# A change to a kernel

A Trainium2 kernel in raw Bass. Each change is traced through the code before it is run; then its result is given, and at the end why.

## The inputs

From the reference program:

~~~python
D_MODEL = 1024
BATCH = 1
SEQ = 512
DEPTH = 1
CHUNK = 64
LOOKBACK_CHUNKS = 8
Q_BLOCK = 128
HEAD_DIM = 64
N_HEADS_A = 8
N_HEADS_B = 8
WIDTH_A = N_HEADS_A * HEAD_DIM
WIDTH_B = N_HEADS_B * HEAD_DIM
REL_CLIP = 128
N_IN = 3 * WIDTH_A + 3 * WIDTH_B + N_HEADS_B + 2 * D_MODEL
_SPLITS = list(np.cumsum([WIDTH_A, WIDTH_A, WIDTH_A, WIDTH_B, WIDTH_B, WIDTH_B,
                          N_HEADS_B, D_MODEL])[:].astype(int))
N_EXPERTS = 64
TOP_K = 8
N_GROUPS = 8
TOPK_GROUPS = 4
EXPERT_FF = 256
SHARED_FF = 256
ROUTED_SCALE = 2.5
EXPERT_BLOCK = 256
EPS = 1e-6
NEG_INF = -1e30
kernel_name = "hybrid_chunked_fox_moe_adaln_trunk"
_drawn_inputs = setup_inputs
def setup_inputs(seed: int = 0) -> dict:
    key = jax.random.key(seed)
    ks = jax.random.split(key, 24)
    f32 = jnp.float32
    def nrm(k, shape, scale):
        return jax.random.normal(k, shape, f32) * scale
    L, D = DEPTH, D_MODEL
    return {
        "x": nrm(ks[0], (BATCH, SEQ, D), 1.0),
        "c": nrm(ks[1], (BATCH, D), 1.0),
        "ada_w": nrm(ks[2], (L, D, 6 * D), 0.5 * D ** -0.5),
        "ada_b": nrm(ks[3], (L, 6 * D), 0.02),
        "mix_norm_g": 1.0 + nrm(ks[4], (L, D), 0.05),
        "w_in": nrm(ks[5], (L, D, N_IN), D ** -0.5),
        "b_fgate": jax.random.uniform(ks[6], (L, N_HEADS_B), f32, 1.0, 4.0),
        "qn_a": 1.0 + nrm(ks[7], (L, HEAD_DIM), 0.05),
        "kn_a": 1.0 + nrm(ks[8], (L, HEAD_DIM), 0.05),
        "qn_b": 1.0 + nrm(ks[9], (L, HEAD_DIM), 0.05),
        "kn_b": 1.0 + nrm(ks[10], (L, HEAD_DIM), 0.05),
        "rel_bias": nrm(ks[11], (L, N_HEADS_A, 2 * REL_CLIP + 1), 0.5),
        "w_proj_a": nrm(ks[12], (L, WIDTH_A, D), WIDTH_A ** -0.5),
        "w_proj_b": nrm(ks[13], (L, WIDTH_B, D), WIDTH_B ** -0.5),
        "w_out": nrm(ks[14], (L, D, D), D ** -0.5),
        "ffn_norm_g": 1.0 + nrm(ks[15], (L, D), 0.05),
        "w_router": nrm(ks[16], (L, D, N_EXPERTS), D ** -0.5),
        "router_bias": nrm(ks[17], (L, N_EXPERTS), 0.01),
        "w_gate_e": nrm(ks[18], (L, N_EXPERTS, D, EXPERT_FF), D ** -0.5),
        "w_up_e": nrm(ks[19], (L, N_EXPERTS, D, EXPERT_FF), D ** -0.5),
        "w_down_e": nrm(ks[20], (L, N_EXPERTS, EXPERT_FF, D), EXPERT_FF ** -0.5),
        "w_gate_s": nrm(ks[21], (L, D, SHARED_FF), D ** -0.5),
        "w_up_s": nrm(ks[22], (L, D, SHARED_FF), D ** -0.5),
        "w_down_s": nrm(ks[23], (L, SHARED_FF, D), SHARED_FF ** -0.5),
    }
def setup_inputs(seed=0):
    import zlib
    import numpy as np
    out = dict(_drawn_inputs(seed))
    spreads = {}
    factors = {'mix_norm_g': 3.594,
     'qn_a': 7.682,
     'kn_a': 8.0,
     'qn_b': 7.954,
     'kn_b': 6.779,
     'rel_bias': 2.778}
    for name, (base, spread) in spreads.items():
        noise = np.random.default_rng([zlib.crc32(name.encode()), seed]).standard_normal(out[name].shape)
        drawn = base * np.exp(spread * noise) if base else spread * noise
        out[name] = __import__('jax').numpy.asarray(drawn.astype(out[name].dtype))
    for name, factor in factors.items():
        out[name] = (out[name] * factor).astype(out[name].dtype)
    return out
~~~

## The kernel

This version passes the check below. Parts that the changes do not touch are left out, as marked.

~~~python
import contextlib
import numpy as np
import concourse.bass as bass
from concourse import mybir
P = 128
D = 1024
S = 512
DH = 64
HA = 8
NH = 16
NT = S // P
KD = D // P
E = 64
# ... lines 14 to 26 left out
NRING = 5
NFULL = 30
SECOND = (2, 3, 4, 5, 6)
NMAIN = E + len(SECOND)
NEXT = 44
NBLK = NMAIN + NEXT
# ... lines 33 to 35 left out
def block_order():
# ... lines 37 to 40 left out
    for at, cols in enumerate(full):
        rest.append(cols)
# ... lines 43 to 46 left out
COLS = block_order()
NM = len(COLS)
LOADS = [c for cols in COLS for c in cols if c < E]
def expert_column(c):
    return c if c < E else SECOND[c - E]
USES = [[LOADS.index(expert_column(c)) for c in cols] for cols in COLS]
LAST = [max(n for n, qs in enumerate(USES) if q in qs) for q in range(E)]
COPIES = [sum(len(cols) for cols in COLS[:n]) for n in range(NM + 1)]
PAIRS = [COPIES[n] - n for n in range(NM + 1)]
def sum_order():
    into, singles = [], 0
    for n, cols in enumerate(COLS):
        if len(cols) == 2:
            into.append((0, 1))
        elif n >= NM - TAIL:
# ... lines 62 to 67 left out
def sums_before(a, n):
    return sum(a in into for into in INTO[:n]) + (a == 0 and n > NM - TAIL)
# ... lines 70 to 74 left out
C_TOK2, C_M, C_E, C_LOW, C_SC, C_NEG1 = 640, 648, 692, 693, 757, 765
C_CJ, C_CAP, C_LT, C_BR, C_BC = 893, 893 + NMAIN, 957 + NMAIN, 1021 + NMAIN, 1085 + NMAIN
C_N = 1086 + NMAIN
def constants():
# ... lines 79 to 89 left out
    c[:, C_M:C_M + NEXT] = np.arange(NEXT)[None]
    c[:, C_E:C_E + 1] = p
# ... lines 92 to 95 left out
    c[:, C_CJ:C_CJ + NMAIN] = np.concatenate([column, SECOND])[None]
# ... lines 97 to 107 left out
def build(nc, a):
# ... lines 109 to 111 left out
    with st:
        def sb(name, shape, dt=f32):
            return st.enter_context(nc.sbuf_tensor(name, shape, dt))
        def sem(name):
            return st.enter_context(nc.semaphore(name))
        h2_dram = nc.dram_tensor("h2_rows", (S, D), f32).ap()
        sum_dram = nc.dram_tensor("second_sum", (S, D), f32).ap()
        ext_dram = nc.dram_tensor("bias_rows", (P, HA, EXT), f32).ap()
        cst = sb("cst", [P, C_N])
        R_XM = sb("R_XM", [P, 8192])
        R_HT = sb("R_HT", [P, 4096])
        R_Z = sb("R_Z", [P, 12288])
        R_G = sb("R_G", [P, 8192])
        R_WT = sb("R_WT", [P, 12800])
        R_S = sb("R_S", [P, 3616])
        R_A = sb("R_A", [P, 1024])
        R_W, R_T = R_WT[:, 0:8192], R_WT[:, 8192:12800]
        X = R_XM[:, 0:4096].rearrange("p (t n) -> p t n", t=NT)
        MOD = R_XM[:, 4096:8192].rearrange("p (r n) -> p r n", r=4)
        HT = R_HT[:, :].rearrange("p (k s) -> p k s", k=KD)
        Z = R_Z[:, :].rearrange("p (r t n) -> p r t n", r=3, t=NT)
        G = R_G[:, :].rearrange("p (r t n) -> p r t n", r=2, t=NT)
        WR = R_W[:, :].rearrange("p (b k n) -> p b k n", b=2, k=KD)
        AD = R_T[:, 0:4096].rearrange("p (b k n) -> p b k n", b=2, k=KD)
        AF = [R_Z[:, 2048 * u:2048 * (u + 1)].rearrange("p (k n) -> p k n", k=KD) for u in range(6)]\
# ... lines 137 to 142 left out
        GN = R_G[:, 0:1024]
        QKT = R_HT[0:DA, 0:2048].rearrange("p (b r s) -> p b r s", b=2, r=2)
        PTS = R_HT[:, 2048:3328]
        TB = R_A[:, :].rearrange("p (b s) -> p b s", b=2)
        T4 = R_T[:, :].rearrange("p (h s) -> p h s", h=9)
        PB = R_S[:, 0:2560].rearrange("p (b s) -> p b s", b=2)
        QS = R_S[:, 2560:3616].rearrange("p (b r t d) -> p b r t d", b=2, r=2, t=NT)
        YT = R_T[:, 0:4096].rearrange("p (k s) -> p k s", k=KD)
        WPA = R_W[:, 0:4096].rearrange("p (k n) -> p k n", k=4)
        WPB = R_W[:, 4096:8192].rearrange("p (k n) -> p k n", k=4)
        MT = HT
# ... lines 154 to 160 stand in the diff
        RX = R_HT[:, 0:NBLK * 10].bitcast(bf16).rearrange("p (j t c) -> p j t c", j=NBLK, t=NT)
        PM = R_HT[:, 1400:1400 + 4 * NBLK].rearrange("p (j t) -> p j t", j=NBLK)
        def tab(at):
            return R_HT[:, at:at + 256].rearrange("p (t e) -> p t e", t=NT)
        SC, BI, MB, RP, SEL, WT, Q1 = (tab(1856 + 256 * n) for n in range(7))
        M8 = R_A[:, 512:768].rearrange("p (g v) -> p g v", g=32)
        GT = R_HT[:, 3392:3648].rearrange("p (t g u) -> p t g u", t=NT, g=NG)
# ... lines 168 to 174 stand in the diff
        XT = R_G[:, 2048:4096].rearrange("p (b k s) -> p b k s", b=2, k=KD)
        SIL = R_G[:, 4096:4608].rearrange("p (b n) -> p b n", b=2)
        AR = R_G[:, 4608:5120].rearrange("p (b n) -> p b n", b=2)
        AT = R_G[:, 5120:5632].rearrange("p (b k s) -> p b k s", b=2, k=2)
        OB = R_G[:, 5632:7680].rearrange("p (b n) -> p b n", b=2)
        AH = R_S[:, 0:512].bitcast(bf16).rearrange("p (b t s) -> p b t s", b=2, t=NT)
# ... lines 181 to 188 left out
        TABS = R_G[:, 1024:1024 + HA * NTAB].rearrange("p (h n) -> p h n", h=HA)
        EXTS = R_G[:, 4096:4096 + HA * EXT].rearrange("p (h n) -> p h n", h=HA)
# ... lines 191 to 199 left out
        OH = sb("OH", [E, 2, NBLK])
        RK = sb("RK", [E, 3, E])
        etab = sb("etab_sb", [1, NBLK], i32)
        nover = sb("nover", [1, 1], i32)
        slx = sb("slx", [P, 8, 4])
        slc = sb("slc", [P, NCOL])
        wres = R_S[:, 3072:3072 + 4 * NBLK].rearrange("p (j t) -> p j t", j=NBLK)
# ... lines 207 to 209 left out
        PS = st.enter_context(nc.psum_tensor("PS", [P, 8, 512], f32))
        ident = cst[:, C_ID:C_ID + P]
        ones = cst[:, C_ONE:C_ONE + P]
        s_cst, s_rows, s_gn, s_qkg, s_small, s_tab = map(sem, (
            "cst_loaded", "rows_loaded", "gain_loaded", "qk_gains_loaded", "small_loaded", "table_loaded"))
        s_id = sem("identity_loaded")
        s_x = [sem(f"x_loaded{t}") for t in range(NT)]
        s_af = [sem(f"first_ada_loaded{u}") for u in range(8)]
        s_rx = sem("x_reciprocals_ready")
        s_rowst, s_ada1, s_mcol, s_hm, s_hma = map(sem, (
            "rows_turned", "first_ada_done", "mod_columns_ready", "h_ready_dve", "h_ready_act"))
        s_modb, s_wf, s_ext, s_extw, s_t4, s_t4c, s_t4f = map(sem, (
            "mod_bias_loaded", "wf_loaded", "ext_built", "ext_written", "bias_tiles_loaded", "causal_loaded",
            "far_bias_filled"))
        s_ada = [sem(f"ada_loaded{b}") for b in range(2)]
        s_w = [sem(f"w_in_loaded{b}") for b in range(2)]
        s_cact, s_acc, s_ones, s_madd, s_mod2 = map(sem, (
            "c_act_ready", "ada_sums_ready", "ada_spread", "mod_added", "mod2_ready"))
        s_ssx, s_hrow, s_xpose, s_ht = map(sem, ("x_root_ready", "h_row_ready", "h_transposed", "ht_ready"))
        s_f, s_e, s_lf, s_cum, s_cumr = map(sem, ("f_done", "softplus_part", "log_f_ready", "cum_done", "cum_ready"))
        s_proj, s_zfree, s_ss, s_root, s_norm = map(sem, (
            "proj_done", "proj_evacuated", "qk_squares_ready", "qk_roots_ready", "qk_normed"))
        s_t4m, s_stage, s_tb, s_tq, s_qkev, s_s, s_sred, s_nmx, s_exp = map(sem, (
            "bias_masked", "qk_staged", "bias_staged", "qk_transposed", "qkt_ready", "scores_done",
            "scores_taken", "negmax_ready", "probs_ready"))
        s_pt, s_ptd, s_pta, s_pv, s_y = map(sem, (
            "probs_transposed", "pt_ready_dve", "pt_ready_act", "pv_done", "y_ready"))
        s_yt, s_yted, s_ytea, s_wp, s_u, s_m, s_mt, s_mte, s_wo, s_o, s_x2 = map(sem, (
            "y_transposed", "yt_ready_dve", "yt_ready_act", "w_proj_loaded", "u_done", "m_ready",
            "m_transposed", "mt_ready", "w_out_loaded", "out_done", "x2_ready"))
        s_ss2, s_h2, s_h2t, s_h2te, s_ws, s_rt, s_sct, s_sc = map(sem, (
            "x2_root_ready", "h2_row_ready", "h2_transposed", "h2t_ready", "shared_loaded",
            "router_done", "router_scores_ready", "router_scores_turned"))
        s_hb = [sem(f"h2_written{b}") for b in range(2)]
        s_sgu, s_ssil, s_sact, s_sat, s_sate, s_sdn, s_sx = map(sem, (
            "shared_gu_done", "shared_silu_ready", "shared_act_ready", "shared_at_done",
            "shared_at_ready", "shared_down_done", "shared_added"))
        s_sel, s_pos, s_q1, s_ob, s_oend, s_oh1, s_tr, s_trd, s_xm, s_tabs = map(sem, (
            "selected", "positions_done", "slots_ready", "over_counts_ready", "over_ends_done",
            "over_onehot_ready", "tables_transposed", "tables_ready_t", "ext_tables_done", "tables_ready"))
        s_rxc = sem("token_columns_ready")
        s_w12 = sem("weight_parts_added")
        s_xgi = sem("gather_buffers_set")
        s_wgu = [sem(f"gate_up_loaded{n}") for n in range(NRING)]
        s_wd = [sem(f"down_loaded{n}") for n in range(NRING)]
        s_slc, s_high = sem("slot_columns_copied"), sem("upper_tokens_ready")
        s_gat = [sem(f"gathered{b}") for b in range(2)]
        s_sum = [sem(f"added_to_sum{n}") for n in range(2)]
        s_ah, s_ohd, s_sl, s_xt, s_xtd, s_xta, s_gu, s_silu, s_act, s_at, s_ate, s_dn, s_oe, s_ri = map(sem, (
# ... lines 259 to 265 stand in the diff
        def need(eng, s, value):
            if isinstance(value, int) and value <= 0:
                return
            eng.wait_ge(s, value)
        def overflow_blocks(eng, nblk, body):
            with eng.Fori(0, OVER_GROUPS) as g:
                with eng.If(2 * OVER_PAIRS * g + NM < nblk):
                    with eng.Fori(0, OVER_PAIRS) as q:
                        for b in range(2):
                            i = OVER_PAIRS * g + q + NM // 2
                            with eng.If(2 * i + b < nblk):
# ... lines 277 to 279 left out
        def columns(j):
            return COLS[j] if isinstance(j, int) and j < NM else (j + (NMAIN - NM),)
        def weights(i, j, b):
            if isinstance(j, int) and j < NM:
                return [(q % NRING, q // NRING + 1) for q in USES[j]]
            return [(b, i + (E // NRING + 2 - NM // 2))]
        def rows(j):
            return NARROW if isinstance(j, int) and j < NM and NWIDE <= COLS[j][0] < NFULL else P
        def pairs(j):
            return PAIRS[j] if isinstance(j, int) and j <= NM else PAIRS[NM]
        def copies(j):
            return j + pairs(j)
        def sums(n, j):
            if isinstance(j, int) and j <= NM:
                return 16 * sums_before(n, j)
            return 16 * (j + (sums_before(0, NM) - NM))
# ... lines 296 to 330 left out
        def _(sp):
# ... lines 332 to 334 left out
            sp.dma_start(cst[:, 0:P], a["consts"][:, 0:P]).then_inc(s_id, 16)
# ... lines 336 to 349 left out
            for t in range(NT):
                sp.dma_start(X[:, t, :], a["x"][P * t:P * (t + 1), :]).then_inc(s_x[t], 16)
            sp.dma_start(cst[:, P:C_N], a["consts"][:, P:C_N]).then_inc(s_cst, 16)
# ... lines 353 to 360 left out
            for n, at in enumerate((3 * D, 4 * D, 2 * D, 5 * D)):
                sp.dma_start(MOD[:, n, :], a["ada_b"][at:at + D].rearrange("(o d) -> o d", o=1)
# ... lines 363 to 380 left out
            sp.wait_ge(s_proj, 36)
            sp.dma_start(WPA, a["w_proj_a"].rearrange("(k p) n -> p k n", p=P)).then_inc(s_wp, 16)
            sp.wait_ge(s_proj, 40)
            sp.dma_start(WPB, a["w_proj_b"].rearrange("(k p) n -> p k n", p=P)).then_inc(s_wp, 16)
            sp.wait_ge(s_yt, 8)
            sp.dma_start(WO, a["w_out"].rearrange("(k p) n -> p k n", p=P)).then_inc(s_wo, 16)
            sp.wait_ge(s_u, 8)
# ... lines 388 to 394 stand in the diff
                sp.dma_start(a["out"][P * t:P * (t + 1), :], X[:, t, :]).then_inc(s_out, 16)
            def load_gate_up(n, e):
                sp.dma_start(WX[n][:, 0:2048], a["w_gate_e"][bass.ds(e, 1)].rearrange(
                    "o (p k) n -> p (o k n)", p=P)).then_inc(s_wgu[n], 16)
                sp.dma_start(WX[n][:, 2048:4096], a["w_up_e"][bass.ds(e, 1)].rearrange(
                    "o (p k) n -> p (o k n)", p=P)).then_inc(s_wgu[n], 16)
            def load_down(n, e):
                sp.dma_start(WX[n][:, 4096:6144], a["w_down_e"][bass.ds(e, 1)].rearrange(
                    "o (p k) n -> p (o k n)", p=P)).then_inc(s_wd[n], 16)
            def expert(c):
                return sp.value_load(etab[0:1, bass.ds(c, 1)], min_val=0, max_val=E - 1)
            sp.wait_ge(s_o, 8)
# ... lines 407 to 432 stand in the diff
                sp.wait_ge(s_gu, j - 1)
                load_gate_up(b, e)
                sp.wait_ge(s_dn, 2 * (j - 1))
                load_down(b, e)
            overflow_blocks(sp, nblk, load_overflow)
        @block.gpsimd
        def _(pool):
# ... lines 440 to 478 left out
            pool.tensor_copy(RX[:, :, :, 0:2], bc(cst[:, C_TOK2:C_TOK2 + 8].rearrange(
                "p (t c) -> p t c", t=NT).unsqueeze(1), [P, NBLK, NT, 2])).then_inc(s_rxc, 1)
# ... lines 481 to 495 left out
            def add_rows(n, index, part):
                pool.indirect_dma_start(
                    out=sum_dram if n else a["out"],
                    out_offset=bass.IndirectOffsetOnAxis(ap=index[0:part.shape[0], 0:1], axis=0),
                    in_=part, in_offset=None, compute_op=ALU.add,
                    bounds_check=S - 1, oob_is_err=False).then_inc(s_sum[n], 16)
            def scatter(i, b):
# ... lines 503 to 505 left out
                into = INTO[j] if isinstance(j, int) and j < NM else (0,)
                for n in into:
                    need(pool, s_sum[n], sums(n, j) + (16 if isinstance(j, int) and j == NM - TAIL else 0))
# ... lines 509 to 512 left out
                    add_rows(0, ridx[b], OB[0:P // 2, b, :])
                    add_rows(1, rhigh[b], OB[P // 2:P, b, :])
            def join_sums():
                pool.wait_ge(s_sum[1], sums(1, NM))
                pool.wait_ge(s_sum[0], sums(0, NM - TAIL))
                pool.dma_start(a["out"], sum_dram, accum_op=ALU.add, max_dma_last_dim=4 * D).then_inc(s_sum[0], 16)
            for j in range(4):
# ... lines 520 to 526 stand in the diff
                    join_sums()
                scatter(j // 2, j % 2)
            def move_overflow(i, b):
                gather(2 * i + b + 4, b)
                scatter(i, b)
            overflow_blocks(pool, nblk, move_overflow)
            pool.wait_ge(s_sum[0], 16 * (nblk + (sums_before(0, NM) - NM)))
            for b in range(2):
                pool.wait_ge(s_gat[b], 16 * ((nblk + (1 - b)) // 2) + 32)
        @block.scalar
        def _(act):
# ... lines 538 to 542 left out
            for t in range(NT):
                act.wait_ge(s_x[t], 16)
                link(act.activation(JUNK, X[:, t, :], ACT.Square, accum_out=ssx[:, t:t + 1]))
            act.wait_ge(s_cst, 16)
            act.activation(ssx[:, 4:8], ssx[:, 0:4], ACT.Sqrt, scale=1.0 / D, bias=cst[:, C_SC:C_SC + 1])\
# ... lines 548 to 556 left out
            def x_row(t):
                if t >= 2:
                    act.wait_ge(s_xpose, 2 * t - 2)
                act.activation(HROW[:, t % 2], X[:, t, :], ACT.Copy, scale=ssx[:, 8 + t:9 + t]).then_inc(s_hrow, 1)
# ... lines 561 to 582 left out
            act.activation(FZ[:, 3], FZ[:, 2], ACT.Ln, bias=cst[:, C_SC + 2:C_SC + 3]).then_inc(s_e, 1)
# ... lines 584 to 588 left out
            act.activation(RQ[:, 0], RQ[:, 0], ACT.Sqrt, bias=cst[:, C_SC + 1:C_SC + 2]).then_inc(s_root, 1)
            act.activation(RQ[:, 1], RQ[:, 1], ACT.Sqrt, scale=1.0 / DH, bias=cst[:, C_SC:C_SC + 1]).then_inc(s_root, 1)
# ... lines 591 to 593 left out
            with act.Fori(0, 2) as r:
                for half in range(2):
                    for t in range(NT):
                        act.wait_ge(s_proj, 24 + 8 * r + 4 * half + t + 1)
                        act.activation(G[:, bass.ds(r, 1), t, SEG * half:SEG * (half + 1)].rearrange("p o n -> p (o n)"),
# ... lines 599 to 649 left out
            for t in range(NT):
                act.wait_ge(s_x2, 2 * t + 2)
                link(act.activation(G[:, 0, t, :], X[:, t, :], ACT.Square, accum_out=ssx[:, t:t + 1]))
                act.activation(ssx[:, 4 + t:5 + t], ssx[:, t:t + 1], ACT.Sqrt, scale=1.0 / D,
                               bias=cst[:, C_SC:C_SC + 1]).then_inc(s_ss2, 1)
# ... lines 655 to 664 left out
            def shared_at(t):
                act.wait_ge(s_sat, t + 1)
                need(act, s_sdn, 2 * (t - 1))
# ... lines 668 to 682 left out
                    .then_inc(s_ate, 1)
            for t in range(3):
                shared_at(t)
            take_xt(0, 0)
            take_xt(1, 1)
            silu(0, 0)
# ... lines 689 to 695 stand in the diff
                j = 2 * i + b
                take_at(j, b)
                with more(act, j + 1):
                    silu(j + 1, 1 - b)
                take_xt(j + 2, b)
            def if_block(eng, j):
                return eng.If(j < nblk)
            for j in range(NM - 1):
                step(j // 2, j % 2, always)
            step((NM - 1) // 2, 1, if_block)
            overflow_blocks(act, nblk, lambda i, b: step(i, b, if_block))
        @block.vector
        def _(dve):
            link = Chain(dve, s_dch)
            def ada_sum(u):
# ... lines 711 to 719 left out
                link(dve.tensor_scalar(acc, src[:, 0], cact[:, 0:1], None, ALU.mult))
                for k in range(1, KD):
                    ins = dve.scalar_tensor_tensor(acc, src[:, k], cact[:, k:k + 1], acc, ALU.mult, ALU.add)
# ... lines 723 to 725 left out
            def mod_add(u, at):
                dve.tensor_tensor(MOD[:, at // D, at % D:at % D + HC], MOD[:, at // D, at % D:at % D + HC],
                                  PS[:, 4 + (u % 4) // 2, HC * (u % 2):HC * (u % 2) + HC], ALU.add).then_inc(s_madd, 1)
# ... lines 729 to 735 left out
            link(dve.tensor_tensor(mcol[:, :, :], PS[:, 4, 0:2 * KD].rearrange("p (r k) -> p r k", r=2),
                                   gcol[:, 1:3, :], ALU.add))
            dve.scalar_tensor_tensor(mcol[:, 1, :], mcol[:, 1, :], 1.0, gcol[:, 0, :], ALU.add, ALU.mult)\
# ... lines 739 to 741 left out
            for k in range(6):
                dve.tensor_scalar(HT[:, k, :], HT[:, k, :], mcol[:, 1, k:k + 1], mcol[:, 0, k:k + 1],
                                  ALU.mult, ALU.add).then_inc(s_hm, 1)
            def log_forget():
                dve.wait_ge(s_f, 1)
                dve.wait_ge(s_small, 32)
                link(dve.tensor_tensor(FZ[:, 0], PS[:, 6, 0:32].rearrange("p (t h) -> p t h", t=NT),
                                       bc(bfg[:, :].unsqueeze(1), [P, NT, HA]), ALU.add))
                link(dve.tensor_scalar(FZ[:, 1], FZ[:, 0], -1.0, None, ALU.mult))
# ... lines 751 to 770 left out
            dve.scalar_tensor_tensor(MOD[:, 1, :], MOD[:, 1, :], 1.0, GN, ALU.add, ALU.mult).then_inc(s_mod2, 1)
# ... lines 772 to 774 left out
            dve.tensor_scalar(CUM[:, 1, :, HA:NH], cps, -1.0, None, ALU.mult).then_inc(s_cumr, 1)
# ... lines 776 to 778 left out
            for r in range(2):
                for half in range(2):
                    dve.wait_ge(s_zfree, 4 + 8 * r + 4 * half + 4)
                    link(dve.tensor_tensor(SQT, Z[:, r, :, SEG * half:SEG * (half + 1)],
                                           Z[:, r, :, SEG * half:SEG * (half + 1)], ALU.mult))
                    link(dve.tensor_reduce(RQ[:, r, :, HA * half:HA * (half + 1)],
                                           SQT.rearrange("p t (h d) -> p t h d", h=HA), AX.X, ALU.add))
# ... lines 786 to 789 left out
            for r in range(2):
                for half in range(2):
                    link(dve.tensor_tensor(qk(r, half), qk(r, half), bc(
                        RQ[:, r, :, HA * half:HA * (half + 1)].unsqueeze(3), [P, NT, HA, DH]), ALU.mult))
                    dve.tensor_tensor(qk(r, half), qk(r, half), bc(
                        QKG[:, r, half, :].unsqueeze(1).unsqueeze(1), [P, NT, HA, DH]), ALU.mult).then_inc(s_norm, 1)
            def take_scores(h, b):
                dve.wait_ge(s_tb, h + 1)
                need(dve, s_pt, 4 * (h - 1))
                for g, tiles in enumerate(((0, 2), (1,), (3,))):
                    dve.wait_ge(s_s, 3 * h + g + 1)
                    settle(dve)
                    for n, i in enumerate(tiles):
                        w, at = P * (i + 1), P * (i * (i + 1) // 2)
                        src = P if i == 2 else 0
                        ins = dve.tensor_tensor_reduce(
                            out=PB[:, b, at:at + w], in0=PS[:, g, src:src + w], in1=TB[:, b, S - w:S],
                            scale=1.0, scalar=-3e38, op0=ALU.add, op1=ALU.max, accum_out=mx[:, b, 0, i:i + 1])
                    ins.then_inc(s_sred, 1)
                dve.wait_ge(s_sred, 3 * h + 3)
                dve.tensor_scalar(mx[:, b, 1, :], mx[:, b, 0, :], -1.0, None, ALU.mult).then_inc(s_nmx, 1)
# ... lines 811 to 814 left out
            def take_y(h, b):
# ... lines 816 to 818 left out
                dve.tensor_tensor(Z[:, 0, :, bass.ds(h * DH, DH)],
                                  PS[:, 3, 0:256].rearrange("p (t d) -> p t d", t=NT),
                                  bc(sm[:, b, 1, :].unsqueeze(2), [P, NT, DH]), ALU.mult).then_inc(s_y, 1)
# ... lines 822 to 846 left out
            for n in range(8):
                t, cols = n // 2, slice(512 * (n % 2), 512 * (n % 2) + 512)
                dve.wait_ge(s_u, n + 1)
                for r in range(2):
                    link(dve.tensor_tensor(G[:, r, t, cols], G[:, r, t, cols], PS[:, 2 * (n % 2) + r, :], ALU.mult))
                dve.tensor_tensor(G[:, 0, t, cols], G[:, 0, t, cols], G[:, 1, t, cols], ALU.add).then_inc(s_m, 1)
            def h2_rows(t):
                dve.wait_ge(s_ss2, t + 1)
                link(dve.reciprocal(ssx[:, 8 + t:9 + t], ssx[:, 4 + t:5 + t]))
                if t >= 2:
                    dve.wait_ge(s_h2t, 2 * t - 2)
                    dve.wait_ge(s_hb[t % 2], 16)
                row = HROW[:, t % 2].rearrange("p (k d) -> p d k", k=KD)
                link(dve.scalar_tensor_tensor(row, by_line(X[:, t, :], KD), ssx[:, 8 + t:9 + t],
                                              by_line(MOD[:, 1, :], KD), ALU.mult, ALU.mult))
                dve.tensor_tensor(row, row, by_line(MOD[:, 0, :], KD), ALU.add).then_inc(s_h2, 1)
# ... lines 863 to 870 stand in the diff
            dve.wait_ge(s_sc, 1)
            gsum, cnt, gm, ng = (gs[:, n, :].rearrange("p (t g) -> p t g", t=NT) for n in range(4))
            link(dve.tensor_copy(SC, PS[:, 5, 0:256].rearrange("p (t e) -> p t e", t=NT)))
            link(dve.tensor_tensor(BI, SC, bc(rbias[:, :].unsqueeze(1), [P, NT, E]), ALU.add))
            for t in range(NT):
                for g in range(NG):
                    ins = dve.max(M8[:, NG * t + g, :], BI[:, t, 8 * g:8 * g + 8])
            link(ins)
            link(dve.tensor_tensor(gs[:, 0, :].unsqueeze(2), M8[:, :, 0:1], M8[:, :, 1:2], ALU.add))
            mine = bc(gsum.unsqueeze(3), [P, NT, NG, NG])
            other = bc(gsum.unsqueeze(2), [P, NT, NG, NG])
            low = bc(cst[:, C_LOW:C_LOW + 64].rearrange("p (g u) -> p g u", g=NG).unsqueeze(1), [P, NT, NG, NG])
            link(dve.tensor_tensor(GE, other, mine, ALU.is_equal))
            link(dve.tensor_tensor(GE, GE, low, ALU.mult))
            link(dve.tensor_tensor(GT, other, mine, ALU.is_gt))
            link(dve.tensor_tensor(GT, GT, GE, ALU.add))
            link(dve.tensor_reduce(cnt, GT, AX.X, ALU.add))
            link(dve.tensor_scalar(gm, cnt, float(TOPG) - 0.5, None, ALU.is_lt))
            link(dve.tensor_scalar(ng, gm, -NEG, NEG, ALU.mult, ALU.add))
            for t in range(NT):
                v = MB[:, t, :].rearrange("p (g u) -> p g u", g=NG)
                link(dve.tensor_tensor(v, BI[:, t, :].rearrange("p (g u) -> p g u", g=NG),
                                       bc(gm[:, t, :].unsqueeze(2), [P, NG, 8]), ALU.mult))
                link(dve.tensor_tensor(v, v, bc(ng[:, t, :].unsqueeze(2), [P, NG, 8]), ALU.add))
# ... lines 895 to 898 left out
            link(dve.tensor_tensor(WT, SC, SEL, ALU.mult))
            link(dve.tensor_reduce(ws[:, 0, :], WT, AX.X, ALU.add))
            link(dve.reciprocal(ws[:, 1, :], ws[:, 0, :]))
            link(dve.tensor_tensor(WT, WT, bc(ws[:, 1, :].unsqueeze(2), [P, NT, E]), ALU.mult))
            link(dve.tensor_scalar(WT, WT, ROUTED_SCALE, None, ALU.mult))
            dve.wait_ge(s_pos, 1)
            link(dve.scalar_tensor_tensor(Q1, PS[:, 4, 0:256].rearrange("p (t e) -> p t e", t=NT), 1.0, SEL,
                                          ALU.add, ALU.mult))
            dve.sem_inc(s_q1, 1)
            link(dve.tensor_tensor(RK[:, 0, :], PS[0:E, 4, 320:384], cst[0:E, C_BR:C_BR + E], ALU.add))
            link(dve.tensor_tensor(ob[:, 6:7], PS[0:E, 4, 256:257], cst[0:E, C_BC:C_BC + 1], ALU.add))
            link(dve.tensor_scalar(RK[:, 1, :], RK[:, 0, :], ob[:, 6:7], None, ALU.is_gt))
            link(dve.scalar_tensor_tensor(RK[:, 2, :], RK[:, 0, :], ob[:, 6:7], cst[0:E, C_LT:C_LT + E],
                                          ALU.is_equal, ALU.mult))
            link(dve.tensor_tensor(RK[:, 1, :], RK[:, 1, :], RK[:, 2, :], ALU.add))
            link(dve.tensor_reduce(ob[:, 7:8], RK[:, 1, :], AX.X, ALU.add))
            link(dve.tensor_scalar(OH[:, 0, 0:NMAIN], cst[0:E, C_CJ:C_CJ + NMAIN], ob[:, 7:8], None, ALU.is_equal))
            link(dve.tensor_tensor(RK[:, 2, :], OH[:, 0, 0:E], cst[0:E, C_CAP:C_CAP + E], ALU.mult))
            link(dve.tensor_reduce(ob[:, 8:9], RK[:, 2, :], AX.X, ALU.add))
            link(dve.tensor_tensor(ob[:, 9:10], PS[0:E, 4, 256:257], ob[:, 8:9], ALU.subtract))
            link(dve.tensor_scalar(ob[:, 0:1], ob[:, 9:10], 0.5, None, ALU.is_gt))
            link(dve.tensor_scalar(ob[:, 1:2], ob[:, 9:10], float(P) + 0.5, None, ALU.is_gt))
            link(dve.tensor_scalar(ob[:, 2:3], ob[:, 9:10], 2.0 * P + 0.5, None, ALU.is_gt))
            link(dve.tensor_tensor(ob[:, 3:4], ob[:, 0:1], ob[:, 1:2], ALU.add))
            dve.tensor_tensor(ob[:, 3:4], ob[:, 3:4], ob[:, 2:3], ALU.add).then_inc(s_ob, 1)
            for n, (dst, bank) in enumerate(((Q1T, 5), (WTT, 6))):
                dve.wait_ge(s_tr, n + 1)
# ... lines 926 to 931 stand in the diff
            link(dve.tensor_scalar(OH[:, 0, late], m40, ob[:, 5:6], None, ALU.is_ge))
            link(dve.scalar_tensor_tensor(OH[:, 0, late], m40, ob[:, 4:5], OH[:, 0, late], ALU.is_lt, ALU.mult))
            link(dve.tensor_scalar(OH[:, 1, late], m40, ob[:, 5:6], float(P), ALU.subtract, ALU.mult))
            dve.scalar_tensor_tensor(OH[:, 1, late], OH[:, 1, late], ob[:, 8:9], OH[:, 0, late], ALU.add, ALU.mult)\
                .then_inc(s_oh1, 1)
            def shared_act(t):
                dve.wait_ge(s_ssil, t + 1)
                dve.tensor_tensor(ACTS[:, t, :].rearrange("p (k d) -> p d k", k=2), by_line(SILS[:, t, :], 2),
                                  by_line(PS[:, t, F:2 * F], 2), ALU.mult).then_inc(s_sact, 1)
# ... lines 941 to 943 left out
            dve.wait_ge(s_rxc, 1)
            link(dve.tensor_copy(PM, PS[:, 4, 0:NT * NBLK].rearrange("p (t m) -> p m t", t=NT)))
            w = PS[:, 5, 0:NT * NBLK].rearrange("p (t m) -> p m t", t=NT)
            link(dve.tensor_copy(RX[:, :, :, W_1], w))
            link(dve.tensor_tensor(wres, w, RX[:, :, :, W_1], ALU.subtract))
            link(dve.tensor_copy(RX[:, :, :, W_2], wres))
# ... lines 950 to 962 stand in the diff
                if len(cols) == 1:
                    dve.tensor_tensor(AH[:, b], bc(cst[:, C_SLOT:C_SLOT + P].unsqueeze(1), [P, NT, P]),
                                      bc(PM[:, bass.ds(cols[0], 1), :].rearrange("p o t -> p (o t)").unsqueeze(2),
                                         [P, NT, P]), ALU.is_equal).then_inc(s_ah, 1)
                else:
                    h = P // 2
                    dve.tensor_tensor(AH[:, b].rearrange("p t (c s) -> p t c s", c=2),
                                      bc(cst[:, C_SLOT:C_SLOT + h].unsqueeze(1).unsqueeze(1), [P, NT, 2, h]),
                                      bc(PM[:, cols[0]:cols[0] + 2, :].rearrange("p c t -> p t c").unsqueeze(3),
                                         [P, NT, 2, h]), ALU.is_equal).then_inc(s_ah, 1)
            def slots(j, b):
# ... lines 974 to 979 left out
                else:
# ... lines 981 to 983 left out
                    dve.tensor_scalar(col(3)[0:h, :], PS[0:h, 7, 2 * NCOL:2 * NCOL + 1], NOTOK, None, ALU.add)\
                        .then_inc(s_high, 1)
                dve.wait_ge(s_slc, copies(j + 1))
                dve.scalar_tensor_tensor(col(1), slc[:, T_HI:T_HI + 1], NOTOK, slc[:, T_LO:T_LO + 1],
                                         ALU.add, ALU.add).then_inc(s_sl, 1)
                dve.tensor_tensor(col(0), slc[:, W_1:W_1 + 1], slc[:, W_2:W_2 + 1], ALU.add).then_inc(s_w12, 1)
                dve.wait_ge(s_w12, j + 1)
                dve.tensor_tensor(col(2), col(0), slc[:, W_3:W_3 + 1], ALU.add).then_inc(s_sl, 1)
                dve.scalar_tensor_tensor(gidx[b][:, :], slc[:, T_HI:T_HI + 1], NOTOK, slc[:, T_LO:T_LO + 1],
                                         ALU.add, ALU.add).then_inc(s_sl, 1)
# ... lines 994 to 997 left out
            def mul(j, b):
                dve.wait_ge(s_silu, j + 1)
                need(dve, s_at, j - 1)
                dve.tensor_tensor(AR[:, b, :].rearrange("p (k d) -> p d k", k=2), by_line(SIL[:, b, :], 2),
                                  by_line(PS[:, b, F:2 * F], 2), ALU.mult).then_inc(s_act, 1)
            def take_o(i, j, b):
                if isinstance(j, int) and 2 <= j < NM:
                    for n in INTO[j - 2]:
                        dve.wait_ge(s_sum[n], sums(n, j - 1))
                elif not isinstance(j, int) or j >= 2:
# ... lines 1008 to 1017 left out
                for half in range(2):
                    dve.wait_ge(s_dn, 2 * j + 1 + half)
                    dve.scalar_tensor_tensor(OB[:, b, 512 * half:512 * half + 512], PS[:, 2 + half, :],
                                             slx[:, bass.ds(j % 8, 1), 2:3].rearrange("p o c -> p (o c)"),
                                             MOD[:, 3, 512 * half:512 * half + 512], ALU.mult, ALU.mult)\
                        .then_inc(s_oe, 1)
            dve.wait_ge(s_tabs, 1)
            for b in range(2):
                dve.wait_ge(s_hb[b], 32)
            nblk = dve.value_load(nover[0:1, 0:1], min_val=0, max_val=NEXT - 4) + NM
            onehot(0, 0)
# ... lines 1029 to 1035 stand in the diff
            shared_rows(0)
            onehot(2, 0)
            onehot(3, 1)
            mul(0, 0)
            slots(2, 0)
            shared_rows(2)
            slots(3, 1)
# ... lines 1043 to 1051 left out
            def if_block(eng, j):
                return eng.If(j < nblk)
            for j in range(NM - 1):
                step(j // 2, j % 2, always)
            step((NM - 1) // 2, 1, if_block)
            overflow_blocks(dve, nblk, lambda i, b: step(i, b, if_block))
        @block.tensor
        def _(pe):
            mm = pe.matmul
            def spread(us):
                for u in us:
                    ins = mm(PS[:, 4 + (u % 4) // 2, HC * (u % 2):HC * (u % 2) + HC], ones, ACC[:, u % 4],
# ... lines 1064 to 1077 left out
            def ada_by_feature(u):
# ... lines 1079 to 1083 left out
                for half in range(2):
                    out, cols = PS[:, 4, 2 * u + half:2 * u + half + 1], slice(P * half, P * half + P)
                    if u in BY_PE:
                        for k in range(KD):
                            ins = mm(out, AF[u][:, k, cols], cact[:, k:k + 1], start=k == 0, stop=k == KD - 1)
                    else:
                        ins = mm(out, ACC[:, BY_DVE.index(u) % 4, cols], ones[:, 0:1], start=True, stop=True)
# ... lines 1091 to 1099 left out
            def forget():
                pe.wait_ge(s_wf, 16)
                for t in range(NT):
                    for k in range(KD):
                        ins = mm(PS[:, 6, HA * t:HA * t + HA], HT[:, k, P * t:P * t + P], WF[:, k, :],
                                 start=k == 0, stop=k == KD - 1)
                ins.then_inc(s_f, 1)
            def project(i, b):
                pe.wait_ge(s_w[b], 16 * (i + 1))
                for t in range(NT):
                    pe.wait_ge(s_zfree, 8 * i + 4 * b + t + 1)
                    for k in range(KD):
                        if isinstance(i, int) and i + b + t == 0:
                            pe.wait_ge(s_hm if k < 6 else s_hma, k + 1 if k < 6 else k - 5)
                        ins = mm(PS[:, t, :], HT[:, k, P * t:P * t + P], WR[:, b, k, :],
# ... lines 1115 to 1125 left out
            for t in range(NT):
                for j in range(t + 1):
                    ins = mm(PS[:, 7, HA * t:HA * t + HA], cst[:, C_TIN:C_TIN + P] if j == t else ones,
# ... lines 1129 to 1140 left out
            def scores(h, b):
                pe.wait_ge(s_qkev, 2 * h + 2)
                for g, tiles in enumerate(((0, 2), (1,), (3,))):
                    need(pe, s_sred, 3 * h - 2 + g)
                    for i in tiles:
                        at = P if i == 2 else 0
                        ins = mm(PS[:, g, at:at + P * (i + 1)], QKT[:, b, 0, P * i:P * i + P],
# ... lines 1148 to 1159 left out
            def pv(h, i):
# ... lines 1161 to 1167 left out
                for j in range(i + 1):
                    ins = mm(PS[:, 3, DH * i:DH * i + DH], PTS[:, at + P * j:at + P * j + P],
# ... lines 1170 to 1220 left out
            def merge(t):
                pe.wait_ge(s_ytea, t + 1)
                for half in range(2):
                    n = 2 * t + half
                    need(pe, s_m, n - 1)
                    for r, w in enumerate((WPA, WPB)):
                        for k in range(4):
                            ins = mm(PS[:, 2 * half + r, :], YT[:, 4 * r + k, P * t:P * t + P],
                                     w[:, k, 512 * half:512 * half + 512], start=k == 0, stop=k == 3)
                    ins.then_inc(s_u, 1)
            def turn_m(t):
                if t == 0:
                    pe.wait_ge(s_ytea, 4)
                pe.wait_ge(s_m, 2 * t + 2)
                for half in range(2):
                    need(pe, s_mte, 2 * t + half - 3)
                    turn(4 + (2 * t + half) % 4, G[:, 0, t, 512 * half:512 * half + 512], s_mt)
# ... lines 1238 to 1247 left out
            for n in range(8):
# ... lines 1249 to 1251 left out
                pe.wait_ge(s_m, 7 if n < 2 else 8)
                need(pe, s_x2, n - 3)
                for k in range(KD):
                    ins = mm(PS[:, n % 4, :], MT[:, k, P * t:P * t + P], WO[:, k, 512 * half:512 * half + 512],
# ... lines 1256 to 1261 left out
            def shared_gate_up(t):
                need(pe, s_x2, 5 + t)
                for k in range(KD):
                    ins = mm(PS[:, t, :].rearrange("p (g n) -> p g n", g=2), H2T[:, k, P * t:P * t + P], WSGU[:, k],
                             start=k == 0, stop=k == KD - 1)
                ins.then_inc(s_sgu, 1)
            pe.wait_ge(s_h2te, 4)
            pe.wait_ge(s_ws, 64)
            shared_gate_up(0)
# ... lines 1271 to 1273 left out
            for k in range(KD):
                ins = mm(PS[0:E, 4, :], WRT[:, k, :], H2T[:, k, :], start=k == 0, stop=k == KD - 1)
# ... lines 1276 to 1280 left out
            shared_gate_up(1)
            shared_gate_up(2)
            pe.wait_ge(s_sel, 1)
            for t in range(NT):
                for j in range(t + 1):
                    mm(PS[:, 4, E * t:E * t + E], cst[:, C_TEX:C_TEX + P] if j == t else ones, SEL[:, j, :],
                       start=j == 0, stop=j == t)
            for j in range(NT):
                mm(PS[0:E, 4, 320:384], ones[:, 0:E], SEL[:, j, :], start=j == 0, stop=j == NT - 1)
            for j in range(NT):
                ins = mm(PS[0:E, 4, 256:257], SEL[:, j, :], ones[:, 0:1], start=j == 0, stop=j == NT - 1)
            ins.then_inc(s_pos, 1)
            pe.wait_ge(s_q1, 1)
            for bank, src in ((5, Q1), (6, WT)):
# ... lines 1295 to 1303 stand in the diff
                for k in range(2):
                    ins = pe.transpose(PS[:, 6, P * k:P * k + P], ACTS[:, t, P * k:P * k + P], ident)
                ins.then_inc(s_sat, 1)
            def shared_down(t):
                pe.wait_ge(s_sate, t + 1)
                for half in range(2):
                    if t > 1:
                        pe.wait_ge(s_sx, (3, 5)[t - 2] + half)
                    for k in range(2):
                        ins = mm(PS[:, (0 if t == 1 else 2) + half, :], AT[:, t % 2, k, :], WSD[:, k, 512 * half:512 * half + 512],
                                 start=k == 0, stop=k == 1)
                    ins.then_inc(s_sdn, 1)
# ... lines 1316 to 1318 left out
            for t in range(NT):
                at = NBLK * t
                mm(PS[:, 4, at:at + NBLK], Q1T[:, P * t:P * t + P], OH[:, 0, :], start=True, stop=False)
                mm(PS[:, 4, at + E:at + NBLK], cst[0:E, C_NEG1:C_NEG1 + P], OH[:, 1, E:NBLK], start=False, stop=True)
                mm(PS[:, 5, at:at + NBLK], WTT[:, P * t:P * t + P], OH[:, 0, :], start=True, stop=True)
            mm(PS[0:1, 7, 0:NBLK], cst[0:E, C_E:C_E + 1], OH[:, 0, :], start=True, stop=True)
            mm(PS[0:1, 7, NBLK:NBLK + 1], ob[:, 3:4], ones[0:E, 0:1], start=True, stop=True).then_inc(s_xm, 1)
            def slot_rows(j, b):
# ... lines 1327 to 1329 left out
                cols = columns(j)
                for t in range(NT):
                    if len(cols) == 1:
                        ins = mm(PS[:, 7, 0:NCOL], AH[:, b, t, :],
                                 RX[:, bass.ds(cols[0], 1), t, :].rearrange("p o c -> p (o c)"),
                                 start=t == 0, stop=t == NT - 1)
                    else:
                        ins = mm(PS[:, 7, 0:2 * NCOL].rearrange("p (o c) -> p o c", o=2), AH[:, b, t, :],
                                 RX[:, cols[0]:cols[0] + 2, t, :], start=t == 0, stop=t == NT - 1)
                if len(cols) == 2:
                    h, n = P // 2, 2 * NCOL
                    for t in range(NT):
                        for c in range(2):
                            ins = mm(PS[0:h, 7, n:n + 1], AH[:, b, t, h:P], RX[:, cols[1], t, c:c + 1],
# ... lines 1344 to 1354 left out
            def gate_up(i, j, b):
# ... lines 1356 to 1362 left out
                for k in range(KD):
                    for h, (n, _) in enumerate(loaded):
                        ins = mm(PS[w * h:w * h + w, b, :].rearrange("p (g n) -> p g n", g=2),
# ... lines 1366 to 1373 left out
            def down(i, j, b):
# ... lines 1375 to 1379 left out
                for half in range(2):
                    need(pe, s_oe, 2 * j - 1 + half)
                    for k in range(2):
                        for h, (n, _) in enumerate(loaded):
                            ins = mm(PS[w * h:w * h + w, 2 + half, :], AT[:, b, k, w * h:w * h + w],
# ... lines 1385 to 1389 left out
            pe.wait_ge(s_tabs, 1)
# ... lines 1391 to 1396 left out
            pe.wait_ge(s_sx, 2)
# ... lines 1398 to 1400 left out
            nblk = pe.value_load(nover[0:1, 0:1], min_val=0, max_val=NEXT - 4) + NM
            def step(i, b, more):
# ... lines 1403 to 1412 left out
                if isinstance(j, int) and j == 0:
                    pe.wait_ge(s_sx, 8)
                down(i, j, b)
            def if_block(eng, j):
                return eng.If(j < nblk)
            for j in range(NM - 1):
                step(j // 2, j % 2, always)
            step((NM - 1) // 2, 1, if_block)
            overflow_blocks(pe, nblk, lambda i, b: step(i, b, if_block))
_INS = ["x", "c", "ada_w", "ada_b", "mix_norm_g", "w_in", "b_fgate", "qn_a", "kn_a", "qn_b", "kn_b", "rel_bias",
        "w_proj_a", "w_proj_b", "w_out", "ffn_norm_g", "w_router", "router_bias", "w_gate_e", "w_up_e", "w_down_e",
        "w_gate_s", "w_up_s", "w_down_s"]
# ... lines 1425 to 1441 left out
~~~

## The check

Each version is built for the chip and then run in the instruction-level simulator with its race detector on. The run must end, and the outputs must be finite and agree with the reference within bounds. A version can fail by a data race, a semaphore race, a deadlock, NaN or inf, wrong values, a read of memory that it has not written, or a refusal by the build. The simulator fills memory that was never written with NaN and refuses most reads of bytes that still belong to an earlier tile.

## Change 1, to the kernel above

~~~diff
--- before.py
+++ after.py
@@ -154,7 +154,9 @@
         WO = R_Z[:, 0:8192].rearrange("p (k n) -> p k n", k=KD)
         H2T = YT
         WSGU = R_W[:, 0:4096].rearrange("p (g k n) -> p k g n", g=2, k=KD)
-        WSD = R_W[:, 4096:6144].rearrange("p (k n) -> p k n", k=2)
+        WSD = R_G[:, 5632:7680].rearrange("p (k n) -> p k n", k=2)
+        SROW = R_HT[:, 2048:4096].rearrange("p (b n) -> p b n", b=2)
+        SCALED = R_G[:, 4096:5120]
         WRT = R_W[:, 6144:6656].rearrange("p (k n) -> p k n", k=KD)
         SILS = R_S[:, 1024:2048].rearrange("p (t n) -> p t n", t=NT)
         ACTS = R_S[:, 2048:3072].rearrange("p (t n) -> p t n", t=NT)
@@ -168,7 +170,7 @@
         GE = R_HT[:, 3648:3904].rearrange("p (t g u) -> p t g u", t=NT, g=NG)
         SCT = R_A[0:E, 0:512]
         Q1T, WTT = R_A[0:E, 0:512], R_A[0:E, 512:1024]
-        WX = [r[:, 6144 * n:6144 * (n + 1)] for r in (R_Z, R_WT) for n in range(2)] + [R_XM[:, 0:6144]]
+        WX = [R_Z[:, 0:6144], R_Z[:, 6144:12288], R_XM[:, 0:6144], R_WT[:, 0:6144], R_WT[:, 6144:12288]]
         WGU = [w[:, 0:4096].rearrange("p (g k n) -> p k g n", g=2, k=KD) for w in WX]
         WDN = [w[:, 4096:6144].rearrange("p (k n) -> p k n", k=2) for w in WX]
         XG = R_G[:, 0:2048].rearrange("p (b n) -> p b n", b=2)
@@ -259,7 +261,9 @@
             "onehot_ready", "slots_done", "slot_rows_ready", "x_transposed", "xt_ready_dve",
             "xt_ready_act", "gu_done", "silu_ready", "act_ready", "act_transposed", "at_ready",
             "down_done", "o_ready", "row_index_ready"))
-        s_out, s_sout = sem("residual_written"), sem("shared_written")
+        s_out = sem("residual_written")
+        s_sout = [sem(f"shared_written{b}") for b in range(2)]
+        s_etab = sem("main_experts_ready")
         s_idle = sem("idle")
         s_dch, s_ach, s_pch = map(sem, ("dve_chain", "act_chain", "pool_chain"))
         block = st.enter_context(nc.Block())
@@ -388,7 +392,8 @@
             sp.dma_start(R_W[:, 6144:6656], a["w_router"].rearrange("(p k) n -> p (k n)", p=P)).then_inc(s_ws, 16)
             sp.dma_start(R_W[:, 0:2048], a["w_gate_s"].rearrange("(p k) n -> p (k n)", p=P)).then_inc(s_ws, 16)
             sp.dma_start(R_W[:, 2048:4096], a["w_up_s"].rearrange("(p k) n -> p (k n)", p=P)).then_inc(s_ws, 16)
-            sp.dma_start(R_W[:, 4096:6144], a["w_down_s"].rearrange("(p k) n -> p (k n)", p=P)).then_inc(s_ws, 16)
+            sp.wait_ge(s_m, 8)
+            sp.dma_start(R_G[:, 5632:7680], a["w_down_s"].rearrange("(p k) n -> p (k n)", p=P)).then_inc(s_ws, 16)
             for t in range(NT):
                 sp.wait_ge(s_h2, t + 1)
                 sp.dma_start(h2_dram[P * t:P * (t + 1), :], HROW[:, t % 2]).then_inc(s_hb[t % 2], 16)
@@ -407,26 +412,23 @@
             for q in range(2):
                 load_gate_up(q, q)
                 load_down(q, q)
-            sp.wait_ge(s_tabs, 1)
-            nblk = sp.value_load(nover[0:1, 0:1], min_val=0, max_val=NEXT - 4) + NM
+            sp.wait_ge(s_etab, 1)
             for q in range(2, E):
                 n, e = q % NRING, expert(LOADS[q])
-                if q == NRING - 1:
+                if q == 2:
                     sp.wait_ge(s_h2, NT)
-                    sp.wait_ge(s_sout, 16 * NT)
+                    sp.wait_ge(s_out, 16 * NT)
                 elif q < NRING:
                     sp.wait_ge(s_sgu, NT)
                     sp.wait_ge(s_rt, 1)
                 else:
                     sp.wait_ge(s_gu, LAST[q - NRING] + 1)
                 load_gate_up(n, e)
-                if q < NRING - 1:
-                    sp.wait_ge(s_sdn, 2 * NT)
-                elif q == NRING - 1:
-                    pass
-                else:
+                if q >= NRING:
                     sp.wait_ge(s_dn, 2 * (LAST[q - NRING] + 1))
                 load_down(n, e)
+            sp.wait_ge(s_tabs, 1)
+            nblk = sp.value_load(nover[0:1, 0:1], min_val=0, max_val=NEXT - 4) + NM
             def load_overflow(i, b):
                 j = 2 * i + b
                 e = expert(j + (NMAIN - NM))
@@ -520,7 +522,8 @@
                 gather(j, j % 2)
             nblk = pool.value_load(nover[0:1, 0:1], min_val=0, max_val=NEXT - 4) + NM
             pool.wait_ge(s_out, 16 * NT)
-            pool.wait_ge(s_sout, 16 * NT)
+            for b in range(2):
+                pool.wait_ge(s_sout[b], 32)
             for j in range(NM):
                 gather(j + 4, j % 2)
                 if j == NM - TAIL:
@@ -689,7 +692,7 @@
             shared_at(3)
             for t in range(NT):
                 act.wait_ge(s_sx, max(4, 2 * t + 2))
-                act.dma_start(sum_dram[P * t:P * (t + 1), :], X[:, t, :]).then_inc(s_sout, 16)
+                act.dma_start(sum_dram[P * t:P * (t + 1), :], SROW[:, t % 2]).then_inc(s_sout[t % 2], 16)
             act.wait_ge(s_tabs, 1)
             nblk = act.value_load(nover[0:1, 0:1], min_val=0, max_val=NEXT - 4) + NM
             def step(i, b, more):
@@ -863,8 +866,8 @@
             for n in range(8):
                 t, cols = n // 2, slice(512 * (n % 2), 512 * (n % 2) + 512)
                 dve.wait_ge(s_o, n + 1)
-                link(dve.tensor_tensor(G[:, 1, t, cols], PS[:, n % 4, :], MOD[:, 2, cols], ALU.mult))
-                dve.tensor_tensor(X[:, t, cols], X[:, t, cols], G[:, 1, t, cols], ALU.add).then_inc(s_x2, 1)
+                link(dve.tensor_tensor(SCALED[:, cols], PS[:, n % 4, :], MOD[:, 2, cols], ALU.mult))
+                dve.tensor_tensor(X[:, t, cols], X[:, t, cols], SCALED[:, cols], ALU.add).then_inc(s_x2, 1)
                 if n % 2 and t:
                     h2_rows(t - 1)
             h2_rows(NT - 1)
@@ -926,6 +929,7 @@
                 dve.tensor_copy(dst, PS[0:E, bank, :]).then_inc(s_trd, 1)
             link(dve.tensor_scalar(OH[:, 1, E:NMAIN], OH[:, 0, E:NMAIN], float(P), None, ALU.mult))
             dve.wait_ge(s_oend, 1)
+            dve.tensor_copy(etab[:, 0:NMAIN], PS[0:1, 7, 256:256 + NMAIN]).then_inc(s_etab, 1)
             late, m40 = slice(NMAIN, NBLK), cst[0:E, C_M:C_M + NEXT]
             link(dve.tensor_copy(ob[:, 4:5], PS[0:E, 7, 0:1]))
             link(dve.tensor_tensor(ob[:, 5:6], ob[:, 4:5], ob[:, 3:4], ALU.subtract))
@@ -950,13 +954,15 @@
             link(dve.tensor_tensor(wres, wres, RX[:, :, :, W_2], ALU.subtract))
             link(dve.tensor_copy(RX[:, :, :, W_3], wres))
             link(dve.tensor_copy(nover[:, :], PS[0:1, 7, NBLK:NBLK + 1]))
-            dve.tensor_copy(etab[:, :], PS[0:1, 7, 0:NBLK]).then_inc(s_tabs, 1)
+            dve.tensor_copy(etab[:, NMAIN:NBLK], PS[0:1, 7, NMAIN:NBLK]).then_inc(s_tabs, 1)
             def shared_rows(t):
+                if t >= 2:
+                    dve.wait_ge(s_sout[t % 2], 16)
                 for n in range(2 * t, 2 * t + 2):
                     cols = slice(512 * (n % 2), 512 * (n % 2) + 512)
                     dve.wait_ge(s_sdn, n + 1)
-                    dve.tensor_tensor(X[:, t, cols], PS[:, (0 if t == 1 else 2) + n % 2, :], MOD[:, 3, cols], ALU.mult)\
-                        .then_inc(s_sx, 1)
+                    dve.tensor_tensor(SROW[:, t % 2, cols], PS[:, (0 if t == 1 else 2) + n % 2, :], MOD[:, 3, cols],
+                                      ALU.mult).then_inc(s_sx, 1)
             def onehot(j, b):
                 need(dve, s_ohd, j - 1)
                 cols = columns(j)
@@ -1029,7 +1035,6 @@
             onehot(1, 1)
             slots(0, 0)
             slots(1, 1)
-            dve.wait_ge(s_out, 16 * NT)
             shared_rows(1)
             take_xt(0, 0)
             take_xt(1, 1)
@@ -1295,9 +1300,10 @@
                 for t in range(NT):
                     ins = pe.transpose(PS[0:E, bank, P * t:P * t + P], src[:, t, :], ident)
                 ins.then_inc(s_tr, 1)
+            shared_gate_up(3)
             pe.wait_ge(s_ob, 1)
+            mm(PS[0:1, 7, 256:256 + NMAIN], cst[0:E, C_E:C_E + 1], OH[:, 0, 0:NMAIN], start=True, stop=True)
             mm(PS[0:E, 7, 0:1], cst[0:E, C_TIN:C_TIN + E], ob[:, 3:4], start=True, stop=True).then_inc(s_oend, 1)
-            shared_gate_up(3)
             def shared_turn(t):
                 pe.wait_ge(s_sact, t + 1)
                 need(pe, s_sate, t)
~~~

### Trace

1. The hunks in order.
- Views: WSD moves from R_W 4096:6144 to R_G 5632:7680. SROW is new at R_HT 2048:4096 (2 x 1024), and SCALED is new at R_G 4096:5120.
- WX: slot 2 becomes R_XM 0:6144; slots 3 and 4 become R_WT 0:6144 and 6144:12288.
- Semaphores: `s_sout` becomes a pair, and `s_etab` is new.
- SP: the w_down_s load waits `s_m` 8. The expert loop waits `s_etab` instead of `s_tabs`, with changed guards for q = 2, 3, 4; the `nblk` load moves below the loop.
- Pool: waits 32 on each `s_sout`.
- ACT: writes sum_dram from SROW.
- DVE: the x2 scratch is SCALED; etab is copied in two parts; `shared_rows` writes SROW and waits `s_sout` for t >= 2; `wait_ge(s_out, 16 * NT)` goes.
- PE: `shared_gate_up(3)` moves ahead of `wait_ge(s_ob, 1)`, and a matmul to bank 7 columns 256:325 is added.

2. WSD load. R_G 4096:8192 is G[:, 1], so does the DMA overwrite live gates? The last reader in the merge is `dve.tensor_tensor(G[:, 0, t, cols], G[:, 0, t, cols], G[:, 1, t, cols], ALU.add).then_inc(s_m, 1)`, n = 0..7. `sp.wait_ge(s_m, 8)` comes after all eight. The former x2 scratch would have hit 5632:7680 afterwards, but it now writes SCALED, ending at 5120. ACT squares go to G[:, 0], below 4096. AT is 5120:5632. The new bytes touch none of these.

3. The other end of WSD's life: OB is exactly R_G 5632:7680. `take_o` writes OB only after `wait_ge(s_dn, 2*j+1+half)`; `down(0)` follows `pe.wait_ge(s_sx, 8)`, and each s_sx increment follows `wait_ge(s_sdn, n + 1)`. All eight shared down halves have read WSD by then. PE still waits `s_ws` 64, four loads of 16, before any shared matmul.

4. SCALED. n = 0 writes columns 0:512, n = 1 writes 512:1024, n = 2 reuses 0:512. Could n = 2's write pass n = 0's add? Both are DVE instructions, whose queue the Trainium skill calls strict FIFO. Between them stands n = 1's linked multiply, a later instruction on that queue, and the wait for `s_o` 3. The write-to-read pair inside one n is linked. SIL and AR share 4096:5120, but block 0's silu needs gate_up(0), which needs DVE's `take_xt(0, 0)`, far later on DVE.

5. Ring slot 2, q = 2: R_XM 0:6144 is all of X (0:4096) plus MOD rows 0 and 1 (4096:6144). Readers of X: the ACT squares, consumed through `s_ss2` by `h2_rows`; `h2_rows` itself, ending in `s_h2`; and the four output DMAs. SP waits `s_h2` 4 and `s_out` 64, the full sum of four DMAs. Formerly `shared_rows` wrote X after that; it now writes SROW. MOD row 3, read by `shared_rows` and `take_o`, lies at 7168:8192, outside the slot, and row 2 at 6144:7168 too. This explains the removed DVE wait: it protected a write to X that no longer exists.

6. Slots 3 and 4. R_WT 0:6144 holds WSGU (0:4096); 6144:12288 holds WRT (6144:6656) and H2T (8192:12288). q = 3 and q = 4 take the `elif q < NRING` branch: `s_sgu` 4 and `s_rt` 1. Those cover every printed reader. The dropped `s_sdn` wait belonged to WSD, which has left R_WT. From q = 5, slot 0 waits `s_gu` LAST[0]+1 and `s_dn` 2*(LAST[0]+1), as before; at q = 63, slot 3 waits on LAST[58]. Overflow uses slots 0 and 1, whose addresses are unchanged.

7. The early expert table. NMAIN = 69. The new matmul reads OH[:, 0, 0:69], completed by DVE before `s_ob`, with a K = 64 column C_E, and writes one partition, 276 bytes of one bank. C_E lies in the constants loaded once and is the same operand the final table uses. The following matmul has `start=True` in the same bank. Does it destroy columns 256:325? The Trainium skill's PSUM page says that the first-matmul flag clears written-bits over the bank and not data; nothing accumulates there later, so the values survive.

8. Bank 7 access. The increment of `s_oend` sits on the second matmul, and the same page says that matmuls complete in program order; DVE waits `s_oend` 1 before reading both results. The later table matmul to bank 7 that reads OH uses all columns of `OH[:, 0, :]`, whose late columns come with `s_oh1`; the exact wait before it is left out. The etab copy precedes that increment on DVE. Earlier bank-7 use by h2 transposes is evacuated by `s_h2te` 8.

9. etab. The first copy writes 0:69 and signals `s_etab`; the second writes 69:113 and signals `s_tabs`. LOADS contains only c < 64, so SP's early loads read the first part. Overflow has j >= NM, so c = j + NMAIN - NM >= 69, read after `s_tabs`. SP and the late DVE copy touch disjoint bytes. `nover` is read after `s_tabs` on SP too. No load in the loop feeds a wait for `s_tabs`, so the move makes no cycle.

10. `shared_gate_up(3)` earlier: bank 3, `need(pe, s_x2, 8)`, H2T and WSGU ready since `s_h2te` and `s_ws`. The DVE copies of banks 5 and 6 and the reads of bank 4 do not touch bank 3.

11. SROW's bytes. R_HT 2048:4096 covers the end of SC, then BI, MB, RP, SEL, WT, Q1/GT and GE (to 3904). RX ends at 1130 and PM at 1852. DVE is the printed user of the scratch tables. PE reads SEL before `s_pos` and Q1, WT before `s_tr` 2; DVE waits both before the transposed copies, well before `shared_rows(1)`. MT's reads ended with `s_o` 8. Lines for some aliases are left out; no printed one conflicts.

12. SROW double buffering. DVE runs rows 1, 0, 2, 3, the place of row 3 being left out. s_sx reads 2, 4, 6, 8. ACT issues t = 0 and t = 1 at 4, t = 2 at 6, t = 3 at 8. Row 2 reuses slot 0 after `s_sout[0]` 16, from t = 0 alone: t = 2 cannot be issued before row 2 is written. Row 3 likewise with `s_sout[1]`. Each semaphore thus has one DMA in flight at the 16 wait, which the DMA page's caution about shared semaphores asks for. Pool's 32 on each is the total of two.

13. Does the new wait form a cycle? ACT reaches the DMAs after `silu(0, 0)` and `shared_at(3)`. DVE before row 2 already waits silu(0) in `mul(0, 0)`. `shared_at(3)` needs `s_sat` 4 and `s_sdn` 4: the fourth shared turn, needing `s_sact` 4 and `s_sate` 3, and downs 0 and 1. None of those printed waits needs row 2; only `shared_down(3)` does, through `s_sx` 5 and 6. The PE call order at lines 1391 to 1400 is left out, so the place of shared_turn(3) is unverified. It must precede shared_down(3), and nothing printed before that depends on row 2.

14. No fault is found on the printed lines. The riskiest new access is the SROW reuse with its DVE-to-ACT wait; `dve.wait_ge(s_sout[t % 2], 16)` closes the overwrite. The residual risk is a hidden alias of R_HT or an unseen PE order that would hang. The forecast is a pass.

Verdict before the run: it passes the check (chance of passing: 83 in 100).

### Result

The version passed the check.

## Why change 1 passed

A near version failed with a data race:

~~~text
PsumBankConflict: PSUM bank conflict (core 0): DVE READ(PS) and the earlier PE WRITE(PS) both use PSUM bank 7, partitions 0-31, and nothing orders them: the earlier instruction is PE instruction #1263 and engine DVE is only synchronized with PE instructions through #1262.
Prior Instruction I-7468 :  PE Matmult out=[dt.float32@PS_set+3584:[[4096, 64], [1, 1]]] in=[dt.float32@ob_set+3:[[10, 64], [1, 1]], dt.float32@cst_set+256:[[1155, 64], [1, 64]]] start_tensor_calc=True stop_tensor_calc=True tile_size=(64, 64) tile_position=(0, 0)  update:S[over_ends_done]++1
[cut]
~~~

From that version to this one:

~~~diff
--- before.py
+++ after.py
@@ -264,5 +264,5 @@
         s_out = sem("residual_written")
         s_sout = [sem(f"shared_written{b}") for b in range(2)]
-        s_main, s_etab = sem("main_experts_ranked"), sem("main_experts_ready")
+        s_etab = sem("main_experts_ready")
         s_idle = sem("idle")
         s_dch, s_ach, s_pch = map(sem, ("dve_chain", "act_chain", "pool_chain"))
@@ -929,7 +929,6 @@
                 dve.tensor_copy(dst, PS[0:E, bank, :]).then_inc(s_trd, 1)
             link(dve.tensor_scalar(OH[:, 1, E:NMAIN], OH[:, 0, E:NMAIN], float(P), None, ALU.mult))
-            dve.wait_ge(s_main, 1)
+            dve.wait_ge(s_oend, 1)
             dve.tensor_copy(etab[:, 0:NMAIN], PS[0:1, 7, 256:256 + NMAIN]).then_inc(s_etab, 1)
-            dve.wait_ge(s_oend, 1)
             late, m40 = slice(NMAIN, NBLK), cst[0:E, C_M:C_M + NEXT]
             link(dve.tensor_copy(ob[:, 4:5], PS[0:E, 7, 0:1]))
@@ -1304,5 +1303,5 @@
             shared_gate_up(3)
             pe.wait_ge(s_ob, 1)
-            mm(PS[0:1, 7, 256:256 + NMAIN], cst[0:E, C_E:C_E + 1], OH[:, 0, 0:NMAIN], start=True, stop=True).then_inc(s_main, 1)
+            mm(PS[0:1, 7, 256:256 + NMAIN], cst[0:E, C_E:C_E + 1], OH[:, 0, 0:NMAIN], start=True, stop=True)
             mm(PS[0:E, 7, 0:1], cst[0:E, C_TIN:C_TIN + E], ob[:, 3:4], start=True, stop=True).then_inc(s_oend, 1)
             def shared_turn(t):
~~~

The easiest place to break is PSUM bank 7, where PE now issues two matmuls in a row. The first writes the main expert table, `PS[0:1, 7, 256:256 + NMAIN]`, columns 256:325 on partition 0. The second writes `PS[0:E, 7, 0:1]`, partitions 0 to 63. The columns are disjoint, but partition 0 puts both in the same bank and quadrant.

The passing version increments only on the second matmul, with `.then_inc(s_oend, 1)`. DVE runs `dve.wait_ge(s_oend, 1)` before copying `etab[:, 0:NMAIN]`. The Trainium skill's PSUM page says matmuls start and complete in program order, so that one increment covers both writes.

The near version put `s_main` on the first matmul, and DVE copied after `dve.wait_ge(s_main, 1)`, with `s_oend` awaited afterwards. Its message names the pair's PE side: #1263, updating `over_ends_done`, out on 64 partitions, while DVE "is only synchronized with PE instructions through #1262". The DVE read is then most likely the `etab` copy, the one read between the two waits. The data it wanted was ready; its neighbour's write was not ordered with it.

The deciding rule is in both message and page: synchronise PSUM by bank and quadrant, not address. The page adds that the hardware does not arbitrate such a collision and raises an error.

The trace in hindsight. The forecast was right. Step 8 decided it: the increment is on the second matmul and DVE waits `s_oend` 1 before reading both results. Step 14 ranked the SROW reuse as riskiest; the near run points to bank 7 instead.

Step 13 is false in "only `shared_down(3)` does": `pe.wait_ge(s_sx, 8)` before `down(0)` also needs row 2. That wait comes later, so the conclusion stands.

Left-out lines carry step 8's claim that the h2 transposes of bank 7 are evacuated, step 11's R_HT aliases, and the order of PE calls in step 13. The pass settles in the simulator that this order does not hang and that no alias of R_HT raced in that run; on a chip this is not run.

To carry over. When a change adds a PSUM matmul beside another in the same bank and quadrant, check that a reader on another engine waits for the last of them, or that the later matmul waits for the reader, even where the columns it reads are complete and disjoint.
